# A change to a kernel

A Trainium2 kernel in Tile. Each change is traced through the code before it is run; then its result is given, and at the end why.

## The inputs

From the reference program:

~~~python
D_MODEL = 1024
BATCH = 1
SEQ = 512
DEPTH = 1
N_META = 16
BLOCK_Q = 128
DIFF_HEADS = 8
DIFF_HEAD_DIM = 64
DIFF_V_DIM = 2 * DIFF_HEAD_DIM
DIFF_QK = DIFF_HEADS * 2 * DIFF_HEAD_DIM
DIFF_WIDTH = DIFF_HEADS * DIFF_V_DIM
SB_HEADS = 16
SB_HEAD_DIM = 64
SB_WIDTH = SB_HEADS * SB_HEAD_DIM
IN_SIZES = [DIFF_QK, DIFF_QK, DIFF_WIDTH, DIFF_WIDTH,
            SB_WIDTH, SB_WIDTH, SB_WIDTH, SB_WIDTH,
            D_MODEL, D_MODEL]
IN_OFFSETS = [int(v) for v in np.cumsum(IN_SIZES)[:-1]]
N_IN = int(sum(IN_SIZES))
DN_ALPHA = (2.0 * DEPTH) ** 0.25
DN_BETA = (8.0 * DEPTH) ** -0.25
LN_EPS = 1e-5
RMS_EPS = 1e-5
kernel_name = 'hybrid_diffattn_stickbreaking_gated_merge'
_drawn_inputs = setup_inputs
def setup_inputs(seed: int = 0) -> dict:
    key = jax.random.key(seed)
    ks = jax.random.split(key, 14)
    f32 = jnp.float32
    x = jax.random.normal(ks[0], (BATCH, SEQ, D_MODEL), f32)
    meta_tokens = jax.random.normal(ks[1], (N_META, D_MODEL), f32)
    emb_ln_g = 1.0 + 0.02 * jax.random.normal(ks[2], (D_MODEL,), f32)
    emb_ln_b = 0.02 * jax.random.normal(ks[3], (D_MODEL,), f32)
    col_scale = np.concatenate([np.full((n,), DN_BETA if i in (2, 6) else 1.0, np.float32)
                                for i, n in enumerate(IN_SIZES)])
    w_in = jax.random.normal(ks[4], (DEPTH, D_MODEL, N_IN), f32) * (D_MODEL ** -0.5) * jnp.asarray(col_scale)
    b_gate = 0.01 * jax.random.normal(ks[5], (DEPTH, 2, D_MODEL), f32)
    diff_lambda = 0.1 * jax.random.normal(ks[6], (DEPTH, 4, DIFF_HEAD_DIM), f32)
    diff_subln_g = 1.0 + 0.02 * jax.random.normal(ks[7], (DEPTH, DIFF_V_DIM), f32)
    w_br_diff = jax.random.normal(ks[8], (DEPTH, DIFF_WIDTH, D_MODEL), f32) * (DIFF_WIDTH ** -0.5) * DN_BETA
    w_br_sb = jax.random.normal(ks[9], (DEPTH, SB_WIDTH, D_MODEL), f32) * (SB_WIDTH ** -0.5) * DN_BETA
    w_out = jax.random.normal(ks[10], (DEPTH, D_MODEL, D_MODEL), f32) * (D_MODEL ** -0.5) * DN_BETA
    ln_g = 1.0 + 0.02 * jax.random.normal(ks[11], (DEPTH, D_MODEL), f32)
    ln_b = 0.02 * jax.random.normal(ks[12], (DEPTH, D_MODEL), f32)
    return {'x': x, 'meta_tokens': meta_tokens, 'emb_ln_g': emb_ln_g, 'emb_ln_b': emb_ln_b,
            'w_in': w_in, 'b_gate': b_gate, 'diff_lambda': diff_lambda, 'diff_subln_g': diff_subln_g,
            'w_br_diff': w_br_diff, 'w_br_sb': w_br_sb, 'w_out': w_out, 'ln_g': ln_g, 'ln_b': ln_b}
def setup_inputs(seed=0):
    import zlib
    import numpy as np
    out = dict(_drawn_inputs(seed))
    spreads = {}
    factors = {'meta_tokens': 4.293,
     'emb_ln_g': 2.765,
     'emb_ln_b': 2.734,
     'b_gate': 34.679,
     'diff_lambda': 5.519,
     'diff_subln_g': 34.807,
     'ln_g': 7.984,
     'ln_b': 8.168}
    for name, (base, spread) in spreads.items():
        noise = np.random.default_rng([zlib.crc32(name.encode()), seed]).standard_normal(out[name].shape)
        drawn = base * np.exp(spread * noise) if base else spread * noise
        out[name] = __import__('jax').numpy.asarray(drawn.astype(out[name].dtype))
    for name, factor in factors.items():
        out[name] = (out[name] * factor).astype(out[name].dtype)
    return out
~~~

## The kernel

This version passes the check below. Parts that the changes do not touch are left out, as marked.

~~~python
from contextlib import ExitStack
import concourse.bass as bass
import concourse.tile as tile
from concourse import mybir
from concourse.bass import ds, ts
from concourse.masks import make_identity
from concourse._compat import with_exitstack
F32 = mybir.dt.float32
F32R = mybir.dt.float32r
BF16 = mybir.dt.bfloat16
AF = mybir.ActivationFunctionType
ALU = mybir.AluOpType
PSUM = bass.MemoryType.PSUM
P = 128
D = 1024
KT = D // P
S = 512
M = 16
L = M + S
NB = S // P
H2 = L // 2
EPS = 1e-5
LAM_INIT = 0.8 - 0.6
DN_ALPHA = 2.0 ** 0.25
NKEY = [M + P * (i + 1) for i in range(NB)]
AOFF = [0, 256, 640, 1152]
AW = 1792
ZOFF = [0, 144, 416, 816]
ZW = 1344
# ... lines 30 to 37 stand in the diff
def hybrid_block_kernel(ctx: ExitStack, tc: tile.TileContext, x, meta, emb_g, emb_b, w_in, b_gate,
                        diff_lambda, subln_g, w_br_d, w_br_s, w_out, ln_g, ln_b, out):
    nc = tc.nc
    v, s, g, pe = nc.vector, nc.scalar, nc.gpsimd, nc.tensor
    w_in = w_in[0].rearrange("(k p) n -> p k n", p=P)
    w_br_d = w_br_d[0].rearrange("(k p) n -> p k n", p=P)
    w_br_s = w_br_s[0].rearrange("(k p) n -> p k n", p=P)
    w_out = w_out[0].rearrange("(k p) n -> p k n", p=P)
    const = ctx.enter_context(tc.tile_pool(name="const", bufs=1))
    hpool = ctx.enter_context(tc.tile_pool(name="hT", bufs=1))
    wpool = ctx.enter_context(tc.tile_pool(name="w", bufs=3))
    ypool = ctx.enter_context(tc.tile_pool(name="y", bufs=1))
    gpool = ctx.enter_context(tc.tile_pool(name="g", bufs=6))
    dram = ctx.enter_context(tc.tile_pool(name="dram", bufs=1, space=bass.MemoryType.DRAM))
    early = ExitStack()
    apool = early.enter_context(tc.tile_pool(name="a", bufs=3))
    pj = ctx.enter_context(tc.tile_pool(name="pj", bufs=3, space=PSUM))
    psc = ctx.enter_context(tc.tile_pool(name="psc", bufs=2, space=PSUM))
    ptp = ctx.enter_context(tc.tile_pool(name="ptp", bufs=2, space=PSUM))
    pav = ctx.enter_context(tc.tile_pool(name="pav", bufs=1, space=PSUM))
    UNITS = [("d", h) for h in range(8)] + [("s", p) for p in range(8)]
    seq = [("qd", 0), ("qd", 1), ("kd", 0), ("vd", 0)]
    for u, (kind, n) in enumerate(UNITS):
        if u + 1 < len(UNITS):
            other, i = UNITS[u + 1]
# ... lines 63 to 70 stand in the diff
    items, names, loads = [], [], []
    for n, (kind, i) in enumerate(seq):
        if kind in ("BD", "BS", "wd", "ws"):
            if kind[0] == "B":
                tiles = [(w_br_d if kind == "BD" else w_br_s)[:, :, ts(2 * i + m, P)] for m in range(2)]
            else:
                tiles = [w_in[:, :, ds(COL[x + kind[1]] + i * P, P)] for x in "kv"]
            (a11, a12), (a21, a22) = [[w[:, ts(k, 4)] for k in range(2)] for w in tiles]
            ring = "rawa" if kind[0] == "B" else "rawk"
            o = len(loads)
            if ring == "rawa":
                loads += [(a11, None, "raw"), (a21, (a11,), ring), (a21, (a22,), ring), (a12, None, "raw"), (a22, None, "raw")]
                items += [o, o + 1, (o + 2, o), o + 3, o + 2, o + 4, (None, o + 3)]
            else:
                loads += [(a11, None, "raw"), (a21, (a11,), ring), (a21, (a22, a11), ring), (a12, None, "raw"),
                          (a21, (a22,), ring), (a22, None, "raw")]
                items += [o, o + 1, o + 2, o + 3, o + 4, o + 5, (o + 2, o + 3)]
        elif n < 4:
            items += [None, None]
        else:
            c = COL[kind] + i * P
            items += [len(loads), len(loads) + 1]
            loads += [(w_in[:, ts(k, 4), c:c + P], None, "raw") for k in range(2)]
        names += [(kind, i)] * (len(items) - len(names))
    for c in range(2):
        loads += [(w_out[:, k, ts(c, 512)], None, "raw") for k in range(KT)]
    WOUT = len(loads) - 2 * KT
    left = [0] * len(loads)
    for item in items:
        for l in item if isinstance(item, tuple) else [item]:
            if l is not None:
                left[l] += 1
    for l in range(WOUT, len(loads)):
        left[l] = 1
    raw0 = ypool.tile([P, 4, KT, P], F32, tag="ys", name="raw0")
    raws, second, split, sums, later = {}, {}, [], {}, []
    rings = {"raw": (6, []), "rawk": (5, []), "rawa": (4, [])}
    sum_loads, other_loads = [[l for l, x in enumerate(loads) if (x[2] == "rawk") == y] for y in (True, False)]
    state = {"h": 0, "n": 0, "ahead": 4}
    pools = {"raw": wpool}
    def first_load(n):
        kind, i = seq[n]
        nc.sync.dma_start(raw0[:, n], w_in[:, :, ds(COL[kind] + i * P, P)])
    def fetch(most=99):
        for order in (sum_loads, other_loads):
            while order and most:
# ... lines 117 to 123 left out
                if more is not None:
# ... lines 125 to 127 left out
                    else:
                        for n in range(len(more)):
                            later.append((state["n"] + 3 + 3 * n, lambda l=l: added(l)))
                        later.sort(key=lambda x: x[0])
                raws[l] = raw
                log.append(order.pop(0))
                most -= 1
    def added(l):
        if second.get(l):
            placed(second[l].pop(0), ORDERED[3:])
# ... lines 138 to 148 left out
    def hi(h):
        assert len(split) == h
        item = items[h]
        assert not second.get(item)
        raw = raw0[:, h // 2, ts(h % 2, 4)] if item is None else sums.pop(h) if isinstance(item, tuple) else raws[item]
        wh, wl = [wpool.tile([P, 4, P], F32R, tag=w, name=w, bufs=6) for w in ("wh", "wl")]
        split.append((raw, wh, wl))
        s.copy(wh, raw)
# ... lines 157 to 171 left out
    def take(kind, i, count=2):
        h = state["h"]
        assert names[h:h + count] == [(kind, i)] * count, (names[h:h + count], kind, i)
# ... lines 175 to 185 left out
    def placed(work, engines=ORDERED):
        ins = nc.cur_bb.bb.instructions
        n = len(ins)
        work()
        for e in engines:
            new = next((i for i in ins[n:] if i.engine == e), None)
            old = next((ins[m] for m in range(n - 1, max(n - 400, 0), -1) if ins[m].engine == e), None)
            if new is not None and old is not None:
                follow(new, old)
    def keep_order(first, engines=ORDERED):
        before = {}
# ... lines 197 to 246 left out
    hTh = hpool.tile([P, KT, 48 + L], F32R, tag="hTh", name="hTh")[:, :, 48:]
    hTl = hpool.tile([P, KT, 48 + L], F32R, tag="hTl", name="hTl")[:, :, 48:]
# ... lines 249 to 269 left out
    def rstd(i, shift=False):
# ... lines 271 to 273 left out
        if shift:
            nmr[i] = rp.tile([P, 1], F32, tag="nmr", name="nmr")
            g.tensor_tensor(nmr[i], mv[:, 0:1], negone, op=ALU.mult)
            g.tensor_tensor(nmr[i], nmr[i], rs, op=ALU.mult)
    def norm_s(i, o):
        s.activation(xns[i][:, o], xts[i][:, o], AF.Identity, scale=xrs[:, i:i + 1], bias=nmr[i])
    def norm_v(i, o):
        v.tensor_scalar(xns[i][:, o], xts[i][:, o], xmv[:, i, 0:1], xrs[:, i:i + 1], op0=ALU.subtract, op1=ALU.mult)
# ... lines 282 to 284 left out
    A0 = [[apool.tile([P, S], F32R, tag=f"A{c}", name=f"A{c}") for c in range(2)] for n in range(2)]
# ... lines 286 to 289 left out
    def q_lo(n):
        for c, own, _ in reversed(HEADS):
            v.scalar_tensor_tensor(A0[n][c][HI], pss[n][own], 0.125, A0[n][0][own].bitcast(F32), op0=ALU.mult,
# ... lines 293 to 299 left out
    def pair_of(name, dtype=F32, n=L):
# ... lines 301 to 307 left out
    def scaled(b, k, eng=s):
# ... lines 309 to 311 left out
        else:
            v.tensor_scalar(o, i, cols[:, k:k + 1], cols[:, 8 + k:9 + k], op0=ALU.mult, op1=ALU.add)
    def query(n, o, w, k):
        pe.matmul(pss[n][:, ds(o, w)], raw0[:, n, k, :], hF[k][:, ds(M + o, w)], start=(k == 0), stop=(k == KT - 1))
    HALF = slice(M, M + 256), slice(M + 256, L)
    def high(half, k, copy):
        copy(hTh[:, k, HALF[half]], hF[k][:, HALF[half]])
# ... lines 319 to 328 left out
    def norm0():
        norm_v(0, X0)
        norm_s(0, X1)
        s.copy(cols[:, :16], av0[:, :16])
    def mnorm():
        v.tensor_scalar(mn, mt, mmv[:, 0:1], mrs, op0=ALU.subtract, op1=ALU.mult)
# ... lines 335 to 340 left out
    def meta():
        o = hM
        tmv = tm[:, :KT * M].rearrange("p (k m) -> p k m", k=KT)
        v.tensor_tensor(o, tmv, cols[:, 0:8].unsqueeze(2).to_broadcast([P, KT, M]), op=ALU.mult)
# ... lines 345 to 352 left out
    def lam0():
        for c in range(2):
            v.tensor_tensor_reduce(lscr, lamb[:, 2 * c, :], lamb[:, 2 * c + 1, :], 1.0, 0.0, ALU.mult, ALU.add,
# ... lines 356 to 360 left out
    steps = dict(a=scaled, d=lambda b, k: scaled(b, k, v), x=lambda b, k: query(0, P * b, P, k),
                 y=lambda h, k: query(1, 256 * h, 256, k), s=lambda h, k: high(h, k, s.copy),
                 h=lambda h, k: high(h, k, v.tensor_copy), l=low, N=norms, S=stat)
    steps["t"] = lambda i, j: turn(i, tps[i // 2], range(2 * j, 2 * j + 2))
    steps["F"] = fill
    steps["H"], steps["L"] = lambda n, c: hi(2 * n + c), lambda n, c: lo(2 * n + c)
    words = dict(lam0=lam0, lam1=lam1, lam2=lam2, hm=lambda: s.copy(hTh[:, :, :M], hM), lm=low_meta, norm0=norm0, mnorm=mnorm, mturn=mturn, meta=meta, more=more_banks,
                 m0=lambda: stats(4, 0), m1=lambda: stats(4, 1), mr=lambda: rstd(4))
    def order(text):
        for step in text.split():
            if step in words:
                words[step]()
            else:
                steps[step[0]](*map(int, step[1:]))
# ... lines 375 to 387 left out
    s.copy(cols[:, 16:33], tm[:, 128:145])
    s.mul(g08, cols[:, 32:33], 1.0 - LAM_INIT)
    start.close()
    def proj_tok(res, kind, i):
        n = take(kind, i)
        ps = pj.tile([P, 512], F32, tag="pj", name="ps")
        for k in range(KT):
            if k % 4 == 0:
                prep(n + k // 4 + state["ahead"])
            _, wh, wl = split[n + k // 4]
            pe.matmul(ps, wh[:, k % 4, :], hTh[:, k, M:], start=(k == 0), stop=False)
            pe.matmul(ps, wh[:, k % 4, :], hTl[:, k, M:], start=False, stop=False)
            pe.matmul(ps, wl[:, k % 4, :], hTh[:, k, M:], start=False, stop=(k == KT - 1))
            if k < KT - 1:
                yield 0.64
        res.append(ps)
    def proj_pos(res, kind, i):
        n = take(kind, i)
        for c in range(2):
            ps = pj.tile([P, 512], F32, tag="pj", name="ps")
            if n > 4:
                prep(n + c + state["ahead"])
            for k in range(KT):
                _, wh, wl = split[n + k // 4]
                for m, (a, b) in enumerate(((wh, hTh), (wh, hTl), (wl, hTh))):
                    pe.matmul(ps[:, :H2], a[:, k % 4, :], b[:, k, ts(c, H2)], start=(k == 0 and m == 0),
                              stop=(k == KT - 1 and m == 2))
                if k < KT - 1:
                    yield 0.33
            res.append(ps)
            if c == 0:
                yield 0.33
    def gate(n, j, y, store=None):
        res = []
        yield from proj_tok(res, "g" + n, j)
        sg = gpool.tile([P, S], F32, tag="sg", name="sg")
        s.activation(sg, res[0], AF.Sigmoid)
        v.tensor_tensor(sg, res[0], sg, op=ALU.mult)
        y = y()
        g.tensor_tensor(y, sg, y, op=ALU.mult)
# ... lines 428 to 433 stand in the diff
        yield from proj_tok(res, "m" + "ds"[c], j)
        if t is None:
            t = gpool.tile([P, S], F32, tag="sg", name=f"sm{c}")
        s.activation(t, res[0], AF.Sigmoid, bias=cols[:, 16 + 8 * c + j:17 + 8 * c + j])
        sm[c, j] = t
        yield 0.64
    def run(proj, steps=()):
        steps, now = sorted(steps, key=lambda x: x[0]), 0.0
        for part in proj:
            for dt in part:
                now += dt
                while steps and steps[0][0] <= now:
                    steps.pop(0)[1]()
        for _, step in steps:
            step()
    with tc.tile_pool(name="att", bufs=1) as ap:
        apads = []
        for n in range(2):
            a = ap.tile([P, AW], F32, name=f"apad{n}")
            for i in range(NB):
                g.memset(a[:, AOFF[i] + NKEY[i]:(AOFF + [AW])[i + 1]], 0.0)
            apads.append(a)
        tails = {}
        v4d = ap.tile([P, P], F32R, name="v4d")
        v4s = ap.tile([P, 4, 64], F32R, name="v4s")
        for n in ("d", 0, 1):
            tails[n] = (v4d if n == "d" else v4s[:, 2 * n:2 * n + 2].rearrange("p c d -> p (c d)"),
                        ap.tile([P, 32], F32R, name=f"a4{n}"))
        for t in (v4d, v4s, *(tails[n][1] for n in tails)):
            g.memset(t.bitcast(F32), 0.0)
        E = [ap.tile([P, ZW], F32, name=f"e{c}") for c in range(2)]
        diag, staged = [], []
        K = [ap.tile([P, 2, L], F32R, name=f"k{c}") for c in range(2)]
        for c in range(2):
            g.memset(K[c][HI, 1, :].bitcast(F32), 0.0)
        def stage_q(unit, kind, n):
            res = []
            yield from proj_tok(res, "q" + kind, n)
            ps = res[0]
            A = [apool.tile([P, S], F32R, tag=f"A{c}", name=f"A{c}") for c in range(2)]
            low = gpool.tile([P, S], F32R, tag="sg", name="low")
            s.activation(A[0], ps, AF.Copy, scale=0.125)
            v.scalar_tensor_tensor(low, ps, 0.125, A[0].bitcast(F32), op0=ALU.mult, op1=ALU.subtract)
            for o, src in ((A[1][LO], A[0][HI]), (A[1][HI], low[HI]), (A[0][HI], low[LO])):
                nc.sync.dma_start(o.bitcast(F32), src.bitcast(F32))
            unit["A"] = A
            yield 0.64
        def stage_k(unit, kind, n, direct=False):
            pss = []
            proj = proj_pos(pss, "k" + kind, n)
            for m in range(2):
                while len(pss) == m:
                    yield next(proj, 0.33)
                o, ps = ts(m, H2), pss[m][:, :H2]
                if direct:
                    s.copy(K[0][LO, 0, o], ps[LO])
                    v.tensor_tensor(K[0][LO, 1, o], ps[LO], K[0][LO, 0, o].bitcast(F32), op=ALU.subtract)
                    s.copy(K[0][HI, 0, o], ps[LO])
                    s.copy(K[1][HI, 0, o], ps[HI])
                    v.tensor_tensor(K[1][LO, 1, o], ps[HI], K[1][HI, 0, o].bitcast(F32), op=ALU.subtract)
                    s.copy(K[1][LO, 0, o], ps[HI])
                    continue
                t = ap.tile([P, 2, H2], F32R, tag="ks", name="ks", bufs=2)
                s.copy(t[:, 0], ps)
                v.tensor_tensor(t[:, 1], ps, t[:, 0].bitcast(F32), op=ALU.subtract)
                staged.append((o, t))
        def store_k():
            for o, t in staged:
                for c, own, _ in HEADS:
                    nc.sync.dma_start(K[c][LO, :, o].bitcast(F32), t[own].bitcast(F32))
                    nc.sync.dma_start(K[c][HI, 0, o].bitcast(F32), t[own, 0].bitcast(F32))
            staged.clear()
        def stage_v(unit, kind, n):
            pss = []
            proj = proj_pos(pss, "v" + kind, n)
            vT = ap.tile([P, L], F32, tag="vT", name="vT")
            for m in range(2):
                while len(pss) == m:
                    yield next(proj, 0.33)
                s.copy(vT[:, ts(m, H2)], pss[m][:, :H2])
            unit["vT"] = vT
        def input_sums(k):
            g.tensor_copy(hP[k][:, :, :M], hM[:, k:k + 5:4])
            b11, b12, b21, b22 = [hP[k][:, m, ts(n, H2)] for m in range(2) for n in range(2)]
            v.tensor_tensor(b22, b12, b22, op=ALU.subtract)
            v.tensor_tensor(b12, b11, b12, op=ALU.subtract)
            v.tensor_tensor(b11, b22, b11, op=ALU.subtract)
            v.tensor_tensor(b21, b11, b21, op=ALU.add)
            h, l = tS[0][:, k:k + 5:4], pair_of("tl", F32R)
            s.copy(h, hP[k])
            v.tensor_tensor(l, hP[k], h.bitcast(F32), op=ALU.subtract)
            tL.append(l)
        def stage_kv(unit, kind, n):
            i = take("w" + kind, n, 7)
            x, z, y = [pj.tile([P, 512], F32, tag="pj", name="q")[:, :H2] for m in range(3)]
# ... lines 529 to 535 stand in the diff
                prep(i + q + state["ahead"])
                _, wh, wl = split[i + q]
                bh, bl, m, half = of[b]
                for k in range(4):
                    h, l = bh[:, m + k, ts(half, H2)], bl[m + k][:, ts(half, H2)]
                    for j, (a, b) in enumerate(((wh, h), (wh, l), (wl, h))):
                        pe.matmul(bank, a[:, k, :], b, start=start and k == 0 and j == 0,
                                  stop=k == 3 and j == 2, skip_group_check=not start)
                    yield 0.36
            def keys(m, src):
                t = ap.tile([P, 2, H2], F32R, tag="ks", name="ks", bufs=2)
                s.copy(t[:, 0], src)
                v.tensor_tensor(t[:, 1], src, t[:, 0].bitcast(F32), op=ALU.subtract)
                staged.append((ts(m, H2), t))
            yield from product(0, x, 0)
            s.copy(u, x)
            yield from product(1, z, 5)
            s.copy(z7, z)
            yield from product(2, x, 4, False)
            s.copy(vT[:, :H2], x)
            yield from product(3, y, 1)
            v.tensor_tensor(u, y, u, op=ALU.add)
            keys(0, u)
            yield from product(4, x, 3, False)
            v.tensor_tensor(vT[:, H2:], z7, x, op=ALU.subtract)
            yield from product(5, z, 6, False)
            v.tensor_tensor(vT[:, :H2], z, vT[:, :H2], op=ALU.subtract)
            unit["vT"] = vT
            yield from product(6, x, 2, False)
            keys(1, x)
            store_k()
        def values(unit, kind):
            vT = unit["vT"]
            tv = ptp.tile([P, 512], F32, tag="tp", name="tv")
            for j in range(4):
                pe.transpose(tv[:, ts(j, P)], vT[:, ts(j, P)], ident)
# ... lines 572 to 574 left out
            pe.transpose(t4, vT[:, 512:528], ident)
            if kind == "d":
                V = V.rearrange("p (c j d) -> p c j d", c=2, j=4)
                V = [V[:, c] for c in range(2)]
                s.copy(V[0][:, :3, :], tvv[:, :3, :])
                v.tensor_tensor(V[1][:, :3, :], tvv[:, :3, :], V[0][:, :3, :].bitcast(F32), op=ALU.subtract)
                vf = ap.tile([P, P], F32, tag="vf", name="vf")
                s.copy(vf, tvv[:, 3, :])
                v4 = tails["d"][0]
                s.copy(v4[:M], t4)
                s.copy(v4[32:32 + M], t4)
                v.tensor_tensor(v4[64:64 + M], t4, v4[:M].bitcast(F32), op=ALU.subtract)
                unit["V"] = V, vf
            else:
                V = V.rearrange("p (j c d) -> p j c d", j=4, c=4)
                for h, l, src in ((V[:, :, 0:4:3], V[:, :, 1:3], tvv.rearrange("p j (c d) -> p j c d", c=2)),
                                  (v4s[:M, 0:4:3], v4s[:M, 1:3], t4.rearrange("p (c d) -> p c d", c=2))):
                    s.copy(h, src)
                    v.tensor_tensor(l, src, h.bitcast(F32), op=ALU.subtract)
                s.copy(v4s[32:32 + M, 0:4:3], t4.rearrange("p (c d) -> p c d", c=2))
                unit["V"] = [V[:, :, 2 * c:2 * c + 2].rearrange("p j c d -> p j (c d)") for c in range(2)]
        def logits(A, K, i):
            nk, q = NKEY[i], A[:, ts(i, P)]
            for k0, n in [(0, nk)] if nk <= 512 else [(0, H2), (H2, H2)]:
# ... lines 599 to 601 left out
                yield ps, k0, n
        def transposed(ta, a, head):
# ... lines 604 to 608 left out
            def split(t, w, n, o=0):
                h = ap.tile([P, w], F32R, tag=f"ah{n}", name=f"ah{n}")
                l = ap.tile([P, w], F32R, tag=f"al{n}", name=f"al{n}")
                s.copy(h, t[:, o:o + w])
                v.tensor_tensor(l, t[:, o:o + w], h.bitcast(F32), op=ALU.subtract)
                return h, l
            def part0():
                t0 = ptp.tile([P, 512], F32, tag="tp", name="t0")
                for i in range(4):
                    full(t0, i * P, i, 0)
                ta[0] = split(t0, 512, 0)
            def part1():
                t1 = ptp.tile([P, 512], F32, tag="tp", name="t1")
                strip(t1, 0, 0)
                strip(t1, 416, 3, rot=False)
                for i in range(1, 4):
                    full(t1, 32 + (i - 1) * P, i, 1)
                ta[1] = split(t1, 416, 1)
                a4, t4 = tails[head][1], t1[:M, 416:448]
                s.copy(a4[:M], t4)
                if head == "d":
                    s.copy(a4[64:64 + M], t4)
                v.tensor_tensor(a4[32:32 + M], t4, a4[:M].bitcast(F32), op=ALU.subtract)
            def part2():
# ... lines 633 to 638 left out
                ta[2] = split(t2, 288, 2)
                if head == "d":
                    ta[3] = ap.tile([P, 160], F32, tag="ah3", name="af3")
                    s.copy(ta[3], t2[:, 288:448])
                else:
                    ta[3] = split(t2, 160, 3, 288)
            return [part0, part1, part2]
        biases = []
        def d_scores(unit, h):
            A = unit["A"]
            bias = ap.tile([P, L], F32, tag="bias", name="bias", bufs=2)
            if h == 0:
                g.iota(bias, pattern=[[-1, L]], base=400, channel_multiplier=1, allow_small_or_imprecise_dtypes=True)
                g.affine_select(bias, bias, pattern=[[-1, L]], compare_op=ALU.is_ge, fill=1e30, base=400,
                                channel_multiplier=1)
            g.tensor_scalar(bias, biases[-1] if h else bias, 0.5 if h else -0.5, None, op0=ALU.mult)
            biases.append(bias)
            a = apads[h % 2]
            mn = ap.tile([P, NB, 2, 2], F32, tag="mn", name="mn", bufs=2)
            zs = ap.tile([P, NB, 2], F32, tag="zs", name="zs", bufs=2)
            rz = ap.tile([P, NB, 2], F32, tag="rz", name="rz", bufs=2)
            for i in reversed(range(NB)):
                nk = NKEY[i]
                e = [E[c][:, ZOFF[i]:ZOFF[i] + nk] for c in range(2)]
                for c in range(2):
                    m = mn[:, i, c, :]
                    for n, (ps, k0, use) in enumerate(logits(A[c], K[c], i)):
                        if n == 1:
                            yield
                        b0 = 384 - P * i + k0
                        v.tensor_tensor_reduce(e[c][:, k0:k0 + use], ps[:, :use], bias[:, b0:b0 + use], -1.0, 3e38,
                                               ALU.add, ALU.min, m[:, n:n + 1])
                    if nk > 512:
                        v.tensor_tensor(m[:, 0:1], m[:, 0:1], m[:, 1:2], op=ALU.min)
                    s.activation(e[c], e[c], AF.Exp, scale=-1.0, bias=m[:, 0:1], accum_out=zs[:, i, c:c + 1])
                    if c == 0:
                        yield
                r = rz[:, i, :]
                v.reciprocal(r, zs[:, i, :])
                v.tensor_scalar(r[:, 1:2], r[:, 1:2], nlam, None, op0=ALU.mult)
                v.tensor_scalar(e[0], e[0], r[:, 0:1], None, op0=ALU.mult)
                v.scalar_tensor_tensor(a[:, AOFF[i]:AOFF[i] + nk], e[1], r[:, 1:2], e[0], op0=ALU.mult, op1=ALU.add)
                yield
        def d_values(unit, ta):
            (vh, vl), vf = unit["V"]
            v4, a4 = tails["d"]
            av = pav.tile([P, 512], F32, tag="av", name="av")
            unit["av"] = av
            pe.matmul(av, vh[:, 0, :], ta[0][0], start=True, stop=False)
            pe.matmul(av[:, QOFF[3]:], vf, ta[3], start=False, stop=False)
            pe.matmul(av[:, QOFF[4]:], v4, a4, start=False, stop=False)
            for j in range(1, 3):
                o = av[:, QOFF[j]:]
                pe.matmul(o, vh[:, j, :], ta[j][0], start=False, stop=False)
                pe.matmul(o, vh[:, j, :], ta[j][1], start=False, stop=False)
                pe.matmul(o, vl[:, j, :], ta[j][0], start=False, stop=False)
            pe.matmul(av, vh[:, 0, :], ta[0][1], start=False, stop=False)
            pe.matmul(av, vl[:, 0, :], ta[0][0], start=False, stop=True)
            sq = ap.tile([P, S], F32, tag="sq", name="sq")
            s.activation(sq, av, AF.Square)
            sqh = gpool.tile([P, S], F32R, tag="sg", name="sqh")
            sql = gpool.tile([P, S], F32R, tag="sg", name="sql")
            s.copy(sqh, sq)
            g.tensor_tensor(sql, sq, sqh.bitcast(F32), op=ALU.subtract)
            unit["sq"] = sqh, sql
        def d_norm(unit, h):
            av, sq = unit["av"], unit["sq"]
            ms = ptp.tile([P, 512], F32, tag="tp", name="ms")
            pe.matmul(ms, onesm, sq[0], start=True, stop=False)
            pe.matmul(ms, onesm, sq[1], start=False, stop=True)
            r = ap.tile([P, S], F32, tag="sq", name="r")
# ... lines 710 to 715 left out
            behind("act", h == 7)
            y = gpool.tile([P, S], F32, tag="sg", name="yd")
            v.scalar_tensor_tensor(y, av, g08, r, op0=ALU.mult, op1=ALU.mult)
            nc.sync.dma_start(kept["d"][h], y)
        def s_scores(unit, c, first):
            A = unit["A"]
            a = apads[c]
            sg, om = E
            for i in reversed(range(NB)):
                nk, z0 = NKEY[i], ZOFF[i]
                for n, (ps, k0, use) in enumerate(logits(A[c], K[c], i)):
                    if n == 1:
                        yield
                    o = ds(z0 + k0, use)
                    s.activation(om[:, o], ps[:, :use], AF.Sigmoid, scale=-1.0)
                    behind("act", first)
                    s.activation(sg[:, o], ps[:, :use], AF.Sigmoid)
                    behind("act", first)
                rev = om[:, z0:z0 + nk][:, ::-1]
                v.tensor_tensor_scan(rev, rev, diag[0][:, L - nk:][:, ::-1], 0.0, ALU.mult, ALU.max)
                v.tensor_tensor(a[:, ds(AOFF[i], nk - 1)], sg[:, ds(z0, nk - 1)], om[:, ds(z0 + 1, nk - 1)],
                                op=ALU.mult)
                yield
        def s_values(unit, c, p, ta):
            V = unit["V"]
            v4, a4 = tails[c]
            own, oth = ((LO, HI), (HI, LO))[c]
            av = pav.tile([P, 512], F32, tag="av", name="av")
            pe.matmul(av, V[c][:, 0, :], ta[0][0], start=True, stop=False)
            pe.matmul(av[:, QOFF[4]:], v4, a4, start=False, stop=False)
            for j in range(1, 4):
                o = av[:, QOFF[j]:]
# ... lines 748 to 753 stand in the diff
            placed(lambda: g.dma_start(unit["y"][own], half[own], accum_op=ALU.add), ORDERED[3:])
        def keys_values(unit, kind, n):
            if UNITS.index((kind, n)) >= SEVEN:
                return [stage_kv(unit, kind, n)]
            return [stage_k(unit, kind, n), stage_v(unit, kind, n)]
        def spread(gen, t0, dt, count):
# ... lines 760 to 766 stand in the diff
        for half in range(2):
            prep(8 + half)
        run([stage_v(units[0], *UNITS[0])])
        keep_order(first)
        pending = []
        for u, (kind, n) in enumerate(UNITS):
            unit = units[u]
            if u + 4 == SEVEN:
                pools["rawk"] = ap
            last = u + 1 == len(UNITS)
            proj = [] if last else keys_values(units[u + 1], *UNITS[u + 1])
            if u + 2 < len(UNITS):
                proj.append(stage_q(units[u + 2], *UNITS[u + 2]))
            steps = pending + [(0.6, lambda unit=unit: values(unit, kind))]
# ... lines 781 to 797 stand in the diff
                    diag.append(ap.tile([P, L], F32, tag="bias", name="diag", bufs=2))
                    g.memset(diag[0], 0.0)
                    g.tensor_copy(diag[0][:, L - P:], ident)
                    for a in apads:
                        for i in range(NB):
                            g.memset(a[:, ds(AOFF[i] + NKEY[i] - 1, 1)], 0.0)
                if last:
                    ydT = [pair_of("ydT", n=S) for k in range(4)]
                    ydT = [ydT[k % 4][:, k // 4, :] for k in range(8)]
                    ysT = ypool.tile([P, 8, S], F32, tag="ys", name="ysT")
                    ysT = [ysT[:, k, :] for k in range(8)]
                    unit["y"] = ysT[7]
                    def fill_in(y, of):
                        placed(lambda: nc.sync.dma_start(y, of), [mybir.EngineType.SP])
                    fill_in(ydT[7], kept["d"][7])
                    for m, (y, of) in enumerate(((ydT, "gd"), (ysT, "gs"))):
                        for j in range(7):
                            steps.append((1.3 + 1.5 * (7 * m + j), lambda o=y[j], x=kept[of][j]: fill_in(o, x)))
# ... lines 816 to 825 stand in the diff
                    parts = transposed(ta, apads[c], c)
                    steps += [(7.0 + 6.5 * c + 0.7 * m, f) for m, f in enumerate(parts)]
                    steps.append((10.5 + 6.5 * c, lambda c=c, ta=ta: s_values(unit, c, n, ta)))
            run(proj, steps)
    early.close()
    first = len(nc.cur_bb.bb.instructions)
    lp = ctx.enter_context(tc.tile_pool(name="late", bufs=1))
    lr = ctx.enter_context(tc.tile_pool(name="later", bufs=2))
    pools["rawa"] = lp
    LEFT, RIGHT = ts(0, 256), ts(1, 256)
    def operands(y):
        gh, gl = [lp.tile([P, 7, 4, 256], F32R, tag=n, name=n) for n in ("gh", "gl")]
        def part(i):
            a, b = y[i], y[i + 4]
            t = lp.tile([P, 4, 256], F32, tag="tmp", name="t", bufs=2)
            v.tensor_tensor(t[:, 0, :], a[:, LEFT], a[:, RIGHT], op=ALU.subtract)
            v.tensor_tensor(t[:, 2, :], a[:, RIGHT], b[:, RIGHT], op=ALU.subtract)
            v.tensor_tensor(t[:, 1, :], t[:, 2, :], a[:, LEFT], op=ALU.subtract)
            v.tensor_tensor(t[:, 3, :], t[:, 1, :], b[:, LEFT], op=ALU.add)
            for o, src in ((slice(0, 1), a[:, LEFT].unsqueeze(1)), (slice(1, 3), b.rearrange("p (a n) -> p a n", a=2)),
                           (slice(3, 7), t)):
                s.copy(gh[:, o, i, :], src)
                v.tensor_tensor(gl[:, o, i, :], src, gh[:, o, i, :].bitcast(F32), op=ALU.subtract)
        return (gh, gl), [lambda i=i: part(i) for i in range(4)]
    def pair(kind, p, G, t, done):
        h = take(kind, p, 7)
        gh, gl = G
        of = [(pj, "pj")] * 3 if p % 2 == 0 else [(psc, "sc"), (psc, "sc"), (ptp, "tp")]
        x, z, y = [pool.tile([P, 512], F32, tag=tag, name="q")[:, :256] for pool, tag in of]
        tmp = lp.tile([P, 4, 256], F32, tag="tmp", name="t", bufs=2)
        u, z7, w = c11, c22, c21 = [tmp[:, n, :] for n in range(3)]
        def product(q, bank, n, start=True):
            prep(h + q + state["ahead"])
            _, wh, wl = split[h + q]
            for k in range(4):
                for m, (a, b) in enumerate(((wh, gh), (wh, gl), (wl, gh))):
                    pe.matmul(bank, a[:, k, :], b[:, n, k, :], start=start and k == 0 and m == 0, stop=k == 3 and m == 2,
                              skip_group_check=not start)
                yield 0.35
        yield from product(0, x, 0)
        s.copy(u, x)
        yield from product(1, z, 5)
        s.copy(z7, z)
        yield from product(2, x, 4, False)
        s.copy(w, x)
        yield from product(3, y, 1)
        v.tensor_tensor(c11, y, u, op=ALU.add)
        yield from product(4, x, 3, False)
        v.tensor_tensor(c22, z7, x, op=ALU.subtract)
        v.tensor_tensor(t[0][:, LEFT], t[0][:, LEFT], c11, op=ALU.mult)
        v.tensor_tensor(t[1][:, RIGHT], t[1][:, RIGHT], c22, op=ALU.mult)
        yield from product(5, z, 6, False)
        v.tensor_tensor(c21, z, w, op=ALU.subtract)
        v.tensor_tensor(t[1][:, LEFT], t[1][:, LEFT], c21, op=ALU.mult)
        done(1)
        yield from product(6, x, 2, False)
        v.tensor_tensor(t[0][:, RIGHT], x, t[0][:, RIGHT], op=ALU.mult)
        done(0)
    MD = [sm[0, j] if j < 3 else lp.tile([P, S], F32, tag="td", name="td", bufs=5) for j in range(8)]
    G, parts = operands(ydT)
    early_ms = [gpool.tile([P, S], F32, tag="sg", name="sm1") for j in range(2)]
    run([merge_gate(0, j, MD[j]) for j in range(3, 8)] + [merge_gate(1, j, early_ms[j]) for j in range(2)],
        [(3.5 + 7.5 * i, f) for i, f in enumerate(parts)])
    for p in range(4):
        run([pair("BD", p, G, MD[2 * p:2 * p + 2], lambda m: None)])
    ss = [pair_of("ss", n=S) for j in range(3)]
    MS = early_ms + [t[:, j, :] for t in ss for j in range(2)]
    G, parts = operands(ysT)
    run([merge_gate(1, j, MS[j]) for j in range(2, 7)], [(0.3 + 5.5 * i, f) for i, f in enumerate(parts)])
    MH = [None] * KT
    ML = ypool.tile([P, KT, S], F32R, tag="ys", name="ml")
    def rounded(j):
        pool, tag, bufs = (gpool, "sg", 6) if j < 3 else (lp, "td", 5)
        MH[j] = pool.tile([P, S], F32R, tag=tag, name="mh", bufs=bufs)
        s.copy(MH[j], MS[j])
    def rest(j):
        v.tensor_tensor(ML[:, j, :], MS[j], MH[j].bitcast(F32), op=ALU.subtract)
    def merged(j):
# ... lines 904 to 908 left out
        later.append((state["n"] + wait, lambda: rounded(j)))
        later.append((state["n"] + wait + 1, lambda: rest(j)))
        later.sort(key=lambda x: x[0])
    def split_out(c, k):
        l = WOUT + c * KT + k
        raw = raws[l].rearrange("p a b -> p (a b)")
        s.copy(WO[c][0][:, k, :], raw)
# ... lines 916 to 921 left out
    for p in range(4):
        steps = []
        if p == 3:
            run([merge_gate(1, 7, MS[7])], [(4.4, further)])
            WO = [[hpool.tile([P, KT, 512], F32R, tag=f"hT{x}", name=f"wo0{x}") for x in "hl"]]
            steps = [(0.8 + 1.6 * k, lambda k=k: split_out(0, k)) for k in range(5)]
        run([pair("BS", p, G, MS[2 * p:2 * p + 2], lambda m, p=p: merged(2 * p + m))], steps)
# ... lines 929 to 939 left out
    def residual(t, c):
        hr = hrs[t][c]
        v.scalar_tensor_tensor(hr, hr, xmv[:, t, 0:1], vec["eg", c], op0=ALU.subtract, op1=ALU.mult)
        v.scalar_tensor_tensor(hr, hr, xrs[:, t:t + 1], vec["eb", c], op0=ALU.mult, op1=ALU.add)
# ... lines 944 to 950 left out
    WO.append([lp.tile([P, KT, 512], F32R, tag=f"g{x}", name=f"wo1{x}") for x in "hl"])
# ... lines 952 to 959 left out
    for c in range(2):
        for t in range(NB):
            st, final = sts[t], t == NB - 1
            for o, w in [(0, 256), (256, 256)] if final and c else [(0, 512)]:
# ... lines 964 to 968 left out
                for n, (k, (m, w)) in enumerate(products):
                    pe.matmul(ps, MH[k][:, ts(t, P)] if m == "h" else ML[:, k, ts(t, P)], WO[c]["hl".index(w)][:, k, r],
                              start=(n == 0), stop=(n == 3 * KT - 1))
                if o == 0:
                    for work in MEANWHILE[NB * c + t]:
                        work()
# ... lines 975 to 977 left out
                v.scalar_tensor_tensor(hr[:, r], hr[:, r], DN_ALPHA, ps, op0=ALU.mult, op1=ALU.add)
# ... lines 979 to 987 left out
            def shift(c, o, w):
                a = hrs[t][c][:, ds(o, w)]
                v.scalar_tensor_tensor(a, a, mv[:, 0:1], lgb[0][:, ds(512 * c + o, w)], op0=ALU.subtract, op1=ALU.mult)
            def scale(c, o, w):
                a = hrs[t][c][:, ds(o, w)]
                v.scalar_tensor_tensor(a, a, rs, lgb[1][:, ds(512 * c + o, w)], op0=ALU.mult, op1=ALU.add)
# ... lines 994 to 1008 left out
def kernel(**inputs):
# ... lines 1010 to 1012 left out
    from concourse import mybir as _mybir
    from concourse.bass_utils import run_bass_kernel_spmd as _run
    nc = _bacc.Bacc("TRN2", target_bir_lowering=False, num_devices=1)
    arrays, args = {}, []
    for name in _INS:
        a = _np.ascontiguousarray(inputs[name])
        arrays[f"in_{name}_dram"] = a
        args.append(nc.dram_tensor(f"in_{name}_dram", a.shape, _mybir.dt.from_np(a.dtype), kind="ExternalInput").ap())
    for i, (shape, dtype) in enumerate(_OUTS):
        dt = _mybir.dt.from_np(_np.dtype(dtype))
        args.append(nc.dram_tensor(f"out_{i}_dram", shape, dt, kind="ExternalOutput").ap())
# ... lines 1024 to 1028 left out
~~~

## The check

Each version is built for the chip and then run in the instruction-level simulator with its race detector on. The run must end, and the outputs must be finite and agree with the reference within bounds. A version can fail by a data race, a semaphore race, a deadlock, NaN or inf, wrong values, a read of memory that it has not written, or a refusal by the build. The simulator fills memory that was never written with NaN and refuses most reads of bytes that still belong to an earlier tile. Tile gives a tile its slot at its first write; tiles of one tag take their slots in the order in which the code first writes them, while other ready work may be reordered; a deadlock over slots is found when the kernel is built.

## Change 1, to the kernel above

~~~diff
--- before.py
+++ after.py
@@ -30,8 +30,9 @@
 COL = dict(qd=0, kd=1024, vd=2048, gd=3072, qs=4096, ks=5120, vs=6144, gs=7168, md=8192, ms=9216)
 ORDERED = [mybir.EngineType.PE, mybir.EngineType.DVE, mybir.EngineType.Activation, mybir.EngineType.Pool]
 WARM = 14
-SEVEN = 8
-TD = (0.85, 11.0, 14.5)
+SEVEN = 5
+TD = [(0.85, 11.0, 14.5), (0.95, 13.0, 16.5)]
+GATE_AT = {4: 0, 5: 1, 6: 2, 7: 3, 9: 4, 11: 5, 14: 6}
 QOFF = [0, 96, 224, 352, 480]
 LO, HI = slice(0, 64), slice(64, 128)
 @with_exitstack
@@ -63,8 +64,10 @@
             seq += [(x + other, i) for x in ("w" if u + 1 >= SEVEN else "kv")]
             if u + 2 < len(UNITS):
                 seq.append(("q" + UNITS[u + 2][0], UNITS[u + 2][1]))
+            if u in GATE_AT:
+                seq.append(("gd", GATE_AT[u]))
             if kind == "s":
-                seq += [("gd", n), ("gs", n)]
+                seq.append(("gs", n))
     seq += [("gd", 7), ("md", 0), ("md", 1), ("md", 2), ("gs", 7)]
     seq += [("md", j) for j in range(3, 8)] + [("ms", 0), ("ms", 1)] + [("BD", p) for p in range(4)]
     seq += [("ms", j) for j in range(2, 7)] + [("BS", p) for p in range(3)] + [("ms", 7), ("BS", 3)]
@@ -428,6 +431,26 @@
         if store is not None:
             nc.sync.dma_start(store, y)
         yield 0.64
+    def raw_gate(j, store):
+        res = []
+        yield from proj_tok(res, "gd", j)
+        t = gpool.tile([P, S], F32, tag="sg", name="gr")
+        s.copy(t, res[0])
+        nc.sync.dma_start(store, t)
+        yield 0.64
+    def late_gate(ap, y, projected, store):
+        t = []
+        def load():
+            t.extend(gpool.tile([P, S], F32, tag="sg", name=x) for x in ("gr", "yd"))
+            nc.sync.dma_start(t[0], projected)
+            nc.sync.dma_start(t[1], y)
+        def work():
+            sg = ap.tile([P, S], F32, tag="sq", name="sg")
+            s.activation(sg, t[0], AF.Sigmoid)
+            v.tensor_tensor(t[0], t[0], sg, op=ALU.mult)
+            g.tensor_tensor(t[1], t[0], t[1], op=ALU.mult)
+            nc.sync.dma_start(store, t[1])
+        return load, work
     sm = {}
     def merge_gate(c, j, t=None):
         res = []
@@ -529,7 +552,7 @@
             if not kvt:
                 kvt.append(pair_of("kvt"))
             u, z7 = kvt[0][:, 0, :H2], kvt[0][:, 0, H2:]
-            vT = kvt[0][:, 1, :] if UNITS.index((kind, n)) % 2 == 0 else ap.tile([P, L], F32, tag="vT", name="vT")
+            vT = kvt[0][:, 1, :] if (UNITS.index((kind, n)) - SEVEN) % 2 == 0 else ap.tile([P, L], F32, tag="vT", name="vT")
             of = [(hTh, [hTl[:, k] for k in range(KT)], m, n) for m, n in ((0, 0), (4, 0), (4, 1))]
             of += [(tS[0], [tL[k % 4][:, k // 4] for k in range(KT)], m, n) for m, n in ((0, 1), (0, 0), (4, 1), (4, 0))]
             def product(q, bank, b, start=True):
@@ -748,6 +771,8 @@
                 pe.matmul(o, V[c][:, j, :], ta[j][0], start=False, stop=False)
                 pe.matmul(o, V[c][:, j, :], ta[j][1], start=False, stop=False)
             pe.matmul(av, V[c][:, 0, :], ta[0][1], start=False, stop=True)
+            if "y" not in unit:
+                unit["y"] = gpool.tile([P, S], F32, tag="sg", name="ys")
             half = ap.tile([P, S], F32, tag="sq", name="half")
             s.copy(half[own], av[oth])
             s.copy(unit["y"][own], av[own])
@@ -760,7 +785,7 @@
             return [(t0 + dt * m, lambda: next(gen)) for m in range(count)]
         units = [{} for _ in UNITS]
         tS, tL, kvt = [], [], []
-        kept = {x: [dram.tile([P, S], F32, name=f"{x}{j}") for j in range(8)] for x in ("d", "gd", "gs")}
+        kept = {x: [dram.tile([P, S], F32, name=f"{x}{j}") for j in range(8)] for x in ("d", "r", "gd", "gs")}
         for n in range(2):
             units[n]["A"] = A0[n]
         run([stage_k(units[0], *UNITS[0], True)], [(2.7, then)])
@@ -781,17 +806,19 @@
             pending = []
             if u + 1 < SEVEN:
                 steps.append((9.2, store_k))
-            if u + 4 in (SEVEN + 1, SEVEN + 2):
+            if u in range(SEVEN - 5, SEVEN - 1):
                 if not tS:
                     tS.append(ypool.tile([P, KT, L], F32R, tag="ys", name="tS"))
-                for m in range(2):
-                    steps.append((5.0 + 6.0 * m, lambda k=2 * (u + 3 - SEVEN) + m: placed(lambda: input_sums(k))))
+                steps.append((8.0, lambda k=u + 5 - SEVEN: placed(lambda: input_sums(k))))
+            if u in GATE_AT and u < 14:
+                proj.append(raw_gate(GATE_AT[u], kept["r"][GATE_AT[u]]))
             if kind == "d":
                 ta = {}
-                steps += spread(d_scores(unit, n), 0.0, TD[0], 10)
+                dt, t0, t1 = TD[u in GATE_AT]
+                steps += spread(d_scores(unit, n), 0.0, dt, 10)
                 parts = transposed(ta, apads[n % 2], "d")
-                steps += [(TD[1] + 0.7 * m, f) for m, f in enumerate(parts)]
-                steps.append((TD[2], lambda: d_values(unit, ta)))
+                steps += [(t0 + 0.7 * m, f) for m, f in enumerate(parts)]
+                steps.append((t1, lambda: d_values(unit, ta)))
                 pending = [(3.0 if n < 7 else 5.8, lambda unit=unit, n=n: d_norm(unit, n))]
             else:
                 if n == 0:
@@ -816,10 +843,13 @@
                     proj += [gate("d", n, lambda: ydT[7]), merge_gate(0, 0), merge_gate(0, 1), merge_gate(0, 2),
                              gate("s", n, lambda: ysT[7])]
                 else:
-                    yd, unit["y"] = [gpool.tile([P, S], F32, tag="sg", name=x) for x in ("yd", "ys")]
-                    nc.sync.dma_start(yd, kept["d"][n])
-                    proj += [gate("d", n, lambda yd=yd: yd, kept["gd"][n]),
-                             gate("s", n, lambda unit=unit: unit["y"], kept["gs"][n])]
+                    if GATE_AT.get(u) == n:
+                        yd = gpool.tile([P, S], F32, tag="sg", name="yd")
+                        nc.sync.dma_start(yd, kept["d"][n])
+                        proj.append(gate("d", n, lambda yd=yd: yd, kept["gd"][n]))
+                    else:
+                        steps += zip((12.0, 24.0), late_gate(ap, *(kept[x][n] for x in ("d", "r", "gd"))))
+                    proj.append(gate("s", n, lambda unit=unit: unit["y"], kept["gs"][n]))
                 for c in range(2):
                     ta = {}
                     steps += spread(s_scores(unit, c, n == 0), (2.0 + 4.3 * c) if n == 0 else 4.4 * c, 0.85, 5)
~~~

### Trace

1. The hunks, in the diff's order.
   - Constants: `SEVEN` goes from 8 to 5, `TD` becomes two triples, and `GATE_AT` is new.
   - `seq`: `("gd", GATE_AT[u])` follows the q entry, and s units append only `gs`.
   - `raw_gate`: tag "sg" of `gpool` (6 slots), one `pj` bank, and a store to `kept["r"]`. `late_gate`: two "sg" tiles and one "sq" tile of `ap`.
   - `stage_kv`: the parity that chooses `kvt[0][:, 1]` or the `vT` tag.
   - `s_values`: creates `unit["y"]` if it is absent.
   - `kept`: a fourth set of DRAM tiles, "r".
   - `input_sums`: one per unit, at 8.0, in u = 0..3.
   - d steps: new times. s units: direct gate or late gate.

2. Does the order of `proj` match `seq`, as `take` asserts?
   - u=3: unit 4 has kd, vd (3+1 < 5) and q of d5; no gate.
   - u=4: seq gives wd5, qd6, gd0. The loop gives `keys_values` (5 >= SEVEN, so `stage_kv`), `stage_q`, `raw_gate(0)`.
   - u=7: ws0, qs1, gd3, the same in both.
   - u=9: ws2, qs3, gd4, gs1. The loop gives kv, q, `raw_gate(4)`, `gate("s", 1)`, with a late gate for d1.
   - u=14: ws7, gd6, gs6. The raw gate is barred by `u < 14`, and `GATE_AT.get(14) == 6 == n` takes the direct gate.
   - u=15: `seq` has its own tail, unchanged, and the last branch is unchanged. The names match.

3. Is every `kept["r"][n]` written before its late gate? Stores are r0..r3 at u=4..7, r4 at u=9 and r5 at u=11. Late gates for n=0..5 run at u=8..13. The nearest pairs are r4, stored at 9 and read at 12, and r5, stored at 11 and read at 13. d6 is direct and d7 is in the last branch. No "r" tile is read unwritten. `kept["d"][n]` comes from `d_norm`, the last at u=8, time 5.8. Those are DRAM tiles of a pool, so the write and the load are ordered as a tracked dependency.

4. The "wd" kind is used for the first time. The items branch covers `("BD", "BS", "wd", "ws")` and uses `COL[x + kind[1]]`, so kd and vd. It makes seven items per unit, and `take("w" + kind, n, 7)` asks for seven. The raw loads a11, a12, a22 and three "rawk" loads are as for "ws". `pools["rawk"] = ap` is set at u=1, and the first "wd" belongs to u=4. The ring logic in `fetch` is left out. The spacing of w groups falls from 13 items to 11 where no gate stands between, and nothing printed depends on 13.

5. Are the operand sums ready for u=4? `range(SEVEN - 5, SEVEN - 1)` is 0..3 and `k = u + 5 - SEVEN` is 0..3, so all four run once, at the end of u=3 at the latest. `tS` takes the single "ys" slot, last held by `raw0`. Is `raw0` still read? Its readers are `query` and `hi(h)` for h < 8 with the matching `lo`. The units loop begins after `run([stage_v(units[0]...)])`, whose items are 6 and 7, so items 4..7 are split and the `query` matmuls, the readers of items 0..3, are traced. `prep(8 + half)` has also run. `raw0` is therefore dead in program order. `tS` gives way to `ysT` at u=15, after the last `stage_kv` at u=14.

6. `input_sums` overwrites `hP[k]` in place from u=0. Printed readers of `hF` are `query` and `high`, both in the opening order. `low` belongs to the same group, though its body is left out. `proj_tok` and `proj_pos` read `hTh` and `hTl` only. The residual comes from `hrs`, `xmv`, `xrs`. No later read of the plain values is printed. The body of `pair_of`, and so the slot count for tl and kvt, is left out; the sequence of its calls (four tl, kvt, four ydT) is the same as before.

7. Keys: does `store_k` inside `stage_kv` overwrite `K` before the scores of the current unit have been traced? `d_scores` yields 4 times for i=3 and 2 for each other i, 10 in all, matching count 10. The last starts at 9 × 0.95 = 8.55 with a gate, 7.65 without. `stage_kv` has 28 yields of 0.36, so `store_k` comes at 10.08. The WAR is traced in the right order. For u <= 3 the separate `store_k` at 9.2 remains. u=8 ends its scores at 6.3 + 3.4 = 9.7, also below 10.08.

8. Values: unit 5 uses `kvt`, 6 `vT`, 7 `kvt`, and so on; 15 is (15-5)%2 = 0, now `kvt`. `values(unit)` reads at 0.6, and the next unit's first write of its vT comes after product 2, near 4.3. The two buffers alternate, and the u and z7 part of kvt is a separate half.

9. Unit 15 in kvt has one new meeting: `fill_in(ydT[7], ...)` is traced before `values(15)`. Can ydT need kvt's slot? kvt was first written after all four tl tiles, whose last readers are the products at u=14, and ydT needs four pairs. Even if the fill waited for kvt, what it waits for is transposes fed by `vT`, already written at u=14, and not by a later SP transfer in a printed line. No cycle shows, though the slot count cannot be formed.

10. "sg" slots, s phase, u=9: ys at 10.5, gr and yd at 12.0, low near 15.2, gr of the raw gate near 19.7, the late work at 24.0, and sg of the s gate at 20.32 + 4.48 = 24.8. At most six are created in the unit, low and the raw gr are freed by their DMAs, and all releases come earlier in the code than the seventh creation. At u=10 the s gate's sg is at 19.68 and the late work runs in the tail loop of `run`. Live are ys, gr, yd, sg, four of six. At u=14, yd, ys and two sg. In d units, sqh, sql, yd, low and gr come to five at most. No slot cycle arises.

11. Does `unit["y"]` exist, complete, when the s gate calls `y()`? `s_values` is at 10.5 and 17.0. The earliest call is 10.08 + 5.12 + 4.48 = 19.68, at u=8, u=10 and u=14. c=0 writes the LO half and c=1 the HI half, each followed by the accumulating DMA, before the read. At u=15 `unit["y"]` is preset to `ysT[7]`, so the new branch is skipped.

12. "sq" has one slot in `ap`. The late work's `sg` follows the half of c=1 at 17.0 and is freed by its product. The next user is in the following unit. Engine rules: `raw_gate` reads PSUM on ScalarE, and GpSimd in `late_gate` touches SBUF only. The DMAs move SBUF to DRAM and back.

13. `stage_kv` takes three "pj" banks and uses the last of them, x, until `keys(1, x)`, and the next `proj_tok` starts after it. The d transposes at 13.0, 13.7, 14.4 and `d_values` at 16.5 use ptp and pav, in an order unlike before only in spacing; `d_norm` follows in the next unit at 3.0 (5.8 for d7), within the single pav slot.

14. Accuracy: d5..d7 now take keys and values from the seven-product form in fp32 with high and low parts. The same form already serves all eight s units. Added rounding is of fp32 size, although the exp logits are a different consumer from the sigmoid ones. Space growth is nil in SBUF, since no new tag appears and the new tiles have the shape and bufs their tags had before.

15. Weighing: names, slots, timings and producers agree. The riskiest new access is the write of `tS` over `raw0` at u=0, closed by item 7 having been split before the units loop. Left open are `pair_of`'s ring and `fetch`'s prefetch with the earlier "rawk", where a slot deadlock would be the likeliest failure. The forecast is a pass.

Verdict before the run: it passes the check (chance of passing: 75 in 100).

### Result

The version passed the check.

## Why change 1 passed

A near version read memory that it had not written, or went out of bounds:

~~~text
RuntimeError: Attempt to read data for sbuf tensor ys_6523 (id: 920) accessed memory that's potentially conflicting with
  - ys_5647 (line 775, id: 795)
~~~

From that version to this one:

~~~diff
--- before.py
+++ after.py
@@ -33,5 +33,5 @@
 SEVEN = 5
 TD = [(0.85, 11.0, 14.5), (0.95, 13.0, 16.5)]
-GATE_AT = {4: 0, 5: 1, 6: 2, 7: 3, 8: 4, 10: 5, 12: 6}
+GATE_AT = {4: 0, 5: 1, 6: 2, 7: 3, 9: 4, 11: 5, 14: 6}
 QOFF = [0, 96, 224, 352, 480]
 LO, HI = slice(0, 64), slice(64, 128)
@@ -811,5 +811,5 @@
                     tS.append(ypool.tile([P, KT, L], F32R, tag="ys", name="tS"))
                 steps.append((8.0, lambda k=u + 5 - SEVEN: placed(lambda: input_sums(k))))
-            if u in GATE_AT:
+            if u in GATE_AT and u < 14:
                 proj.append(raw_gate(GATE_AT[u], kept["r"][GATE_AT[u]]))
             if kind == "d":
@@ -844,5 +844,10 @@
                              gate("s", n, lambda: ysT[7])]
                 else:
-                    steps += zip((12.0, 24.0), late_gate(ap, *(kept[x][n] for x in ("d", "r", "gd"))))
+                    if GATE_AT.get(u) == n:
+                        yd = gpool.tile([P, S], F32, tag="sg", name="yd")
+                        nc.sync.dma_start(yd, kept["d"][n])
+                        proj.append(gate("d", n, lambda yd=yd: yd, kept["gd"][n]))
+                    else:
+                        steps += zip((12.0, 24.0), late_gate(ap, *(kept[x][n] for x in ("d", "r", "gd"))))
                     proj.append(gate("s", n, lambda unit=unit: unit["y"], kept["gs"][n]))
                 for c in range(2):
~~~

The easiest break is the read of `unit["y"]` by the s gate, `g.tensor_tensor(y, sg, y, op=ALU.mult)`. It needs both halves: `s_values` writes LO at 10.5 and HI at 17.0, through `s.copy(unit["y"][own], av[own])`. Unit u=14 was the tight one in the near version. `u + 2 < len(UNITS)` fails there, so no `stage_q` lengthens the projections.

In this version u=14 runs `stage_kv` (28 × 0.36 = 10.08), then the direct d gate (8 × 0.64 = 5.12), then seven yields of the s gate (4.48). The read is traced at 19.68, after 17.0. The line that holds it is `proj.append(gate("d", n, lambda yd=yd: yd, kept["gd"][n]))` under `GATE_AT.get(u) == n`, with `14: 6`.

The near version had neither. Its u=14 went from `stage_kv` straight to the s gate, so the read came at 10.08 + 4.48 = 14.56, before the HI half was written. Tile orders conflicting accesses as the code traces them, so no later write could help. The HI bytes of that "sg" slot still belonged to an earlier `ys`, as the message says: `ys_6523` against `ys_5647`. That `ys_6523` is unit 14's tile is likely, from this count; the ids are not tied to units. The deciding rule is the check's refusal to read an earlier tile's bytes.

On a chip. No chip run of this version is shown, and a pass in the simulator leaves that open.

The trace in hindsight. Step 11 decided it, with 10.08 + 5.12 + 4.48 = 19.68 at u=14 against 17.0, though step 15 ranked the `tS` write as the riskiest access instead.

Some steps have false words. Step 4, "from 13 items to 11 where no gate stands between": 11 is 7 + 2 + 2 and includes one gate, gd at u=4..7 or gs at u=8, 10, 12 and 13; with no gate it would be 9. Step 10, "low near 15.2": `low` is created at 10.08 + 4.48 = 14.56.

Step 11's list "at u=8, u=10 and u=14" also lacks u=12 and u=13, which have the same 19.68.

The pass settles, for the check, the doubts left open over `pair_of`'s slots and `fetch`'s prefetch. Steps 4, 6 and 9 rested on those left-out bodies.

To carry over. When work is moved between units whose steps are placed by accumulated yields, recount the trace time of each reader against its last writer in the unit with the fewest yields ahead of the reader, in the near version u=14 with no `stage_q`.
